# A change to a kernel

A Trainium2 kernel in raw Bass. Each change is traced through the code before it is run; then its result is given, and at the end why.

## The inputs

From the reference program:

~~~python
D_MODEL = 1024
BATCH = 1
SEQ = 256
DEPTH = 2
N_A_LAYERS = DEPTH // 2
N_B_LAYERS = DEPTH - N_A_LAYERS
HEAD_DIM = 64
N_HEADS_A = D_MODEL // HEAD_DIM
WIDTH_A = N_HEADS_A * HEAD_DIM
DECAY_LORA = 64
ICLR_LORA = 64
N_HEADS_B = D_MODEL // HEAD_DIM
WIDTH_B = N_HEADS_B * HEAD_DIM
MOBA_BLOCK = 256
MOBA_TOPK = 3
QUERY_CHUNK = 16
ROPE_THETA = 500000.0
ROPE_DIM = HEAD_DIM // 4
RMS_EPS = 1e-6
GN_EPS = 64e-5
NEG = -1e30
DEPTH_2 = 1
N_META = 16
EPS = 1e-6
BLOCK = 128
D_RNN = D_MODEL
RG_BLOCKS = 8
RG_BS = D_RNN // RG_BLOCKS
CONV_W = 4
RG_C = 8.0
MLA_HEADS = 16
Q_LORA = 384
KV_LORA = 256
QK_NOPE = 64
QK_ROPE = 32
V_DIM = 64
ROPE_BASE = 10000.0
PEER_HEADS = 8
PEER_NKEYS = 128
PEER_EXPERTS = PEER_NKEYS * PEER_NKEYS
PEER_QDIM = 256
PEER_TOPK = 16
IN_SIZES = (D_RNN, D_RNN, Q_LORA, KV_LORA, QK_ROPE, D_MODEL, D_MODEL)
IN_SPLITS = tuple(int(s) for s in np.cumsum(IN_SIZES)[:-1])
D_IN = int(sum(IN_SIZES))
_drawn_inputs = setup_inputs
def setup_inputs(seed=0):
    out = dict(first_inputs(seed))
    for name, value in second_inputs(seed + 1).items():
        if name != "x":
            out[name + "_2"] = value
    return out
def setup_inputs(seed=0):
    import zlib
    import numpy as np
    out = dict(_drawn_inputs(seed))
    spreads = {}
    factors = {'gn_w_a': 3.192,
     'gn_b_a': 3.029,
     'norm_kv': 5.745,
     'k_norm': 6.43,
     'norm_b': 5.958,
     'q_norm_b': 8.0,
     'norm1_g_2': 15.472,
     'rg_ba_2': 64.0,
     'rg_bx_2': 64.0,
     'q_norm_g_2': 34.015,
     'kv_norm_g_2': 41.901,
     'norm2_g_2': 121.979,
     'final_g_2': 183.979,
     'conv_b_2': 8.0}
    for name, (base, spread) in spreads.items():
        noise = np.random.default_rng([zlib.crc32(name.encode()), seed]).standard_normal(out[name].shape)
        drawn = base * np.exp(spread * noise) if base else spread * noise
        out[name] = jnp.asarray(drawn.astype(out[name].dtype))
    for name, factor in factors.items():
        out[name] = (out[name] * factor).astype(out[name].dtype)
    return out
~~~

## The kernel

This version passes the check below. Parts that the changes do not touch are left out, as marked.

~~~python
from contextlib import ExitStack
import numpy as np
import concourse.bass as bass
from concourse import mybir
F32 = mybir.dt.float32
U32 = mybir.dt.uint32
ALU = mybir.AluOpType
ACT = mybir.ActivationFunctionType
AX = mybir.AxisListType
P = 128
D = 1024
KT = D // P
T = 256
NM = 16
S = NM + T
TT = T // P
# ... lines 17 to 31 left out
def weight_slots():
    out = [("lora", 2 * KT * LORA)]
    for name in ("k", "v", "r", "g"):
        out += [((name, half, kp), SLOT) for half in range(2) for kp in range(KT // 2)]
    out += [(("out_a", m), SLOT) for m in range(KT)]
    out += [(("kb", m), SLOT) for m in range(KT)] + [(("qb", m), SLOT) for m in range(KT)]
    out += [(("vb", half, kp), SLOT) for half in range(2) for kp in range(KT // 2)]
    out += [(("gateb", m), SLOT) for m in range(KT)]
# ... lines 40 to 55 left out
CONST_WIDTHS = [
    ("ident", P), ("ones", P), ("iota", TOPK), ("headones", P), ("rotate", P), ("cum_in", P), ("cum_ex", P), ("carry", 2),
# ... lines 58 to 76 left out
def constants():
# ... lines 78 to 90 left out
    put("rotate", rot)
# ... lines 92 to 123 left out
def pack_weights(w):
# ... lines 125 to 135 left out
    def rows(m, half, kp):
        return tiles(m[kp * 2 * P:(kp + 1) * 2 * P, half * 512:(half + 1) * 512])
# ... lines 138 to 143 left out
    wide = {
        "k": a[:, ak:ak + D], "v": a[:, av:av + D], "r": a[:, :D], "g": a[:, ag:ag + D], "vb": kv[:, D:],
    }
    panels = {
        "out_a": w["w_out_a"][0], "kb": kv[:, :D], "qb": wb[:, :D], "gateb": wb[:, D:], "out_b": w["w_out_b"][0],
# ... lines 149 to 154 left out
    for key, width in weight_slots():
        if key == "lora":
            m = np.concatenate([tiles(a[:, D:D + LORA]), tiles(a[:, aad:aad + LORA])], 1)
        elif key[0] == "kr":
            m = tiles(np.tile(kr[:, swap] if key[1] else kr, (1, 4)))
        elif key[0] == "vm":
            m = tiles(ukv_v[:, key[1] * 512:(key[1] + 1) * 512])
        elif key[0] == "qr":
            m = np.concatenate([panel(uq_a, key[1]), panel(uq_b, key[1])], 1)
        elif key[0] in wide:
# ... lines 165 to 171 left out
        self.handle, self.count = handle, 0
# ... lines 173 to 178 left out
class Core:
    def __init__(self, nc, ctx):
# ... lines 181 to 185 left out
        self.banks = [ctx.enter_context(nc.psum_tensor(f"bank{i}", [P, 512], F32)) for i in range(8)]
        self.bank_full = [Signal(self.sem(f"bank{i}_full")) for i in range(8)]
        self.bank_free = [Signal(self.sem(f"bank{i}_free")) for i in range(8)]
        self.slot_loaded = [self.sem(f"slot{i}_loaded") for i in range(RING)]
        self.weights_used = Signal(self.sem("weights_used"))
        self.chain = {e: Signal(self.sem(f"{e}_chain")) for e in ("act", "dve", "pool")}
        self.bank_at = {}
# ... lines 193 to 197 left out
    def sem(self, name):
        return self.ctx.enter_context(self.nc.semaphore(name))
    def counted(self, name):
        return Signal(self.sem(name))
    def sbuf(self, name, width):
        return self.ctx.enter_context(self.nc.sbuf_tensor(name, [P, width], F32))
    def claim(self, pe, key, b=None):
        if b is None:
            b = self.next_bank
            self.next_bank = (b + 1) % 8
        n = self.bank_full[b].count
        if n:
            pe.wait_ge(self.bank_free[b].handle, n)
        self.bank_at[key] = (b, n + 1)
        self.bank_full[b].count += 1
        return self.banks[b]
    def full(self, key):
        return self.bank_full[self.bank_at[key][0]].handle, 1
    def filled(self, eng, key):
        b, n = self.bank_at[key]
        eng.wait_ge(self.bank_full[b].handle, n)
        return self.banks[b]
    def free(self, key):
        return self.bank_free[self.bank_at[key][0]].handle, 1
    def copied(self, eng, key):
        b, n = self.bank_at[key]
        eng.wait_ge(self.bank_free[b].handle, n)
    def weights(self, pe, key):
        n = self.slot_no[key]
        pe.wait_ge(self.slot_loaded[n % RING], 16 * (n // RING + 1))
        return self.ring[n % RING]
    def used_by(self, key, bank_key):
        b, n = self.bank_at[bank_key]
        self.slot_freed[self.slot_no[key]] = (self.bank_full[b].handle, n)
    def used_now(self, key):
        handle, one = self.weights_used.up()
        self.slot_freed[self.slot_no[key]] = (handle, self.weights_used.count)
        return handle, one
# ... lines 236 to 253 left out
def cst_of(g):
    def part(name, a=0, b=None):
        at, w = CONST_AT[name]
        return g.cst[:, at + a:at + (w if b is None else b)]
    return part
# ... lines 259 to 263 left out
def time_mix(nc, core, g):
    claim, full, filled, free, copied, link = core.claim, core.full, core.filled, core.free, core.copied, core.link
# ... lines 266 to 298 left out
    gate_sigmoid, key_squares, norms, scaled = sig("gate_sigmoid"), sig("key_squares"), sig("norms"), sig("scaled")
# ... lines 300 to 302 left out
    with nc.Block() as block:
        @block.tensor
        def _(pe):
# ... lines 306 to 311 left out
            slot = core.weights(pe, "lora")
            for n, name in enumerate(("w", "a")):
                bank = claim(pe, ("lora", name))
                for k in range(KT):
                    pe.wait_ge(mixed.handle, n * KT + k + 1)
                    w = slot[:, (n * KT + k) * LORA:(n * KT + k + 1) * LORA]
                    mm = nc.tensor.matmul(bank[0:LORA, 0:T], w, mix[name][:, k, :], start=k == 0, stop=k == KT - 1)
                mm.then_inc(*full(("lora", name)))
            core.used_by("lora", ("lora", "a"))
# ... lines 321 to 331 left out
            def project(n, name):
                pe.wait_ge(mixed.handle, 2 * KT + n + 1)
                for half in range(2):
                    banks = [claim(pe, (name, t, half)) for t in range(TT)]
                    for kp in range(KT // 2):
                        key = (name, half, kp)
                        slot = core.weights(pe, key)
                        for t in range(TT):
                            for i in range(2):
                                k = 2 * kp + i
                                mm = nc.tensor.matmul(banks[t][:, :], mix[name][:, k, t * P:(t + 1) * P],
                                                      slot[:, i * 512:(i + 1) * 512], start=k == 0, stop=k == KT - 1)
                            if kp == KT // 2 - 1:
                                mm.then_inc(*full((name, t, half)))
                        if kp < KT // 2 - 1:
                            mm.then_inc(*core.used_now(key))
                        else:
                            core.used_by(key, (name, TT - 1, half))
            for n, name in enumerate(("k", "v", "r")):
                project(n, name)
# ... lines 352 to 365 left out
            project(3, "g")
            for t in range(TT):
                for n, (name, src) in enumerate(zip(turn_names, (KK, R, K, A))):
                    pe.wait_ge(scaled.handle, 4 * t + n + 1)
                    for quad in range(2):
                        key = ("turn", name, t, quad)
                        bank = claim(pe, key)
                        for i in range(4):
                            j = 4 * quad + i
                            mm = nc.tensor.transpose(bank[:, i * P:(i + 1) * P], tok(src, t)[:, j * P:(j + 1) * P], cst("ident"))
                        mm.then_inc(*full(key))
            for quad in range(2):
                copied(pe, ("turn", "b", TT - 1, quad))
# ... lines 379 to 471 left out
            for t in range(TT):
                pe.wait_ge(y_ready.handle, t + 1)
                for quad in range(2):
                    key = ("turn", "y", t, quad)
                    bank = claim(pe, key)
                    for i in range(4):
                        j = 4 * quad + i
                        mm = nc.tensor.transpose(bank[:, i * P:(i + 1) * P], tok(A, t)[:, j * P:(j + 1) * P], cst("ident"))
                    mm.then_inc(*full(key))
            for quad in range(2):
                copied(pe, ("turn", "y", TT - 1, quad))
            for m in range(KT):
                key = ("out_a", m)
                slot = core.weights(pe, key)
                bank = claim(pe, key)
                for k in range(KT):
                    mm = nc.tensor.matmul(bank[:, 0:T], slot[:, k * P:(k + 1) * P], kT[:, k, :], start=k == 0, stop=k == KT - 1)
                mm.then_inc(*full(key))
                core.used_by(key, key)
        @block.scalar
        def _(act):
# ... lines 493 to 531 left out
            for half in range(2):
                for t in range(TT):
                    bank = filled(act, ("g", t, half))
                    nc.scalar.activation(tok(G, t)[:, half * 512:(half + 1) * 512], bank[:, :], ACT.Sigmoid)\
                      .then_inc(*gate_sigmoid.up())
# ... lines 537 to 551 left out
            for quad in range(2):
                filled(act, ("turn", "b", TT - 1, quad))
# ... lines 554 to 594 left out
        def _(dve):
# ... lines 596 to 657 left out
            for half in range(2):
                for t in range(TT):
                    key = ("g", t, half)
                    dve.wait_ge(gate_sigmoid.handle, 2 * half + t + 1)
# ... lines 662 to 680 left out
            def prepare(t):
                extra, gate = tok(K, t), tok(G, t)
# ... lines 683 to 689 left out
                lk(nc.vector.tensor_tensor(extra, extra, gate, ALU.mult))
                lk(nc.vector.tensor_tensor(gate, gate, rows[0], ALU.mult))
# ... lines 692 to 716 left out
                    for grp in range(4):
                        at = slice(4 * grp, 4 * grp + 4)
                        if lev < 6:
                            key = ("dx", c, lev, grp)
                            bank = filled(dve, key)
                            nc.vector.copy_predicated(X[:, at, :], level("level", lev), tiles(bank[:, :], P)).then_inc(*free(key))
                        key = ("dt", c, lev, grp)
                        bank = filled(dve, key)
                        nc.vector.copy_predicated(XT[:, at, :], level("level_t", lev), tiles(bank[:, :], P)).then_inc(*free(key))
                    if c == 1 and lev == 2:
                        centre(0)
                    if c == 1 and lev == 4:
                        vary(0)
                    if (c, lev) in ((0, 3), (1, 1)):
                        prepare(1 - c)
                if c == 0:
                    bank = filled(dve, "state")
                    copied(dve, "carry")
                    nc.vector.tensor_tensor(tiles(state, HD), tiles(bank[:, :], HD), head_bcast(carry, KT), ALU.mult)\
                      .then_inc(*state_ready.up())
                    dve.wait_ge(state_ready.handle, 1)
                    dve.sem_inc(*free("state"))
                if c == 1:
                    finish_y(0)
            centre(1)
            vary(1)
            finish_y(1)
            for t in range(TT):
                key = ("turn", "y", t, 0)
                bank = filled(dve, key)
                nc.vector.tensor_copy(turned["y"][:, 0:4, t * P:(t + 1) * P], tiles(bank[:, :], P)).then_inc(*free(key))
            for m in range(KT):
                key = ("out_a", m)
                bank = filled(dve, key)
                nc.vector.tensor_tensor(x[:, m, :], x[:, m, :], bank[:, 0:T], ALU.add).then_inc(*free(key))
        @block.gpsimd
        def _(pool):
            nc.gpsimd.memset(g.eps[:, 0:1], RMS_EPS)
            nc.gpsimd.memset(g.eps[:, 1:2], GN_EPS).then_inc(*g.eps_set.up())
            pool.wait_ge(g.eps_set.handle, 1)
            filled(pool, "ss_a")
            nc.gpsimd.memset(unit[13][LORA:LORA + 1, 0:2 * T], 1.0).then_inc(*ones_set.up())
            pool.wait_ge(ones_set.handle, 1)
            pool.wait_ge(scaled.handle, 1)
            for n in range(2):
                pool.dma_start(rows[n], g.row(3 + n)).then_inc(*g.rows_reloaded.dma())
        @block.sync
        def _(sp):
            for n in range(2):
                at = slice(n * KT * S // 2, (n + 1) * KT * S // 2)
                sp.dma_start(g.res[:, at], g.res_in[:, at]).then_inc(*g.x_loaded[n].dma())
            first = 2 * P
            sp.dma_start(g.cst[:, 0:first], g.cst_in[:, 0:first]).then_inc(*g.ones_loaded.dma())
            sp.dma_start(g.vec, g.vec_in).then_inc(*g.vec_loaded.dma())
            core.load_weights(sp, g.stream, 1)
            sp.dma_start(lora2[0:LORA + 1, :], g.low2_in).then_inc(*g.lora_loaded.dma())
            core.load_weights(sp, g.stream, RING)
            sp.dma_start(g.cst[:, first:], g.cst_in[:, first:]).then_inc(*g.cst_loaded.dma())
            for n in range(3):
                sp.dma_start(rows[n], g.row(n)).then_inc(*g.rows_loaded.dma())
            core.load_weights(sp, g.stream, core.slot_no[("out_a", KT - 1)] + 1 + RING)
def moba(nc, core, g):
    claim, full, filled, free, copied, link = core.claim, core.full, core.filled, core.free, core.copied, core.link
    cst, vec = cst_of(g), vec_of(g)
    unit = [core.arena[:, 2048 * i:2048 * (i + 1)] for i in range(16)]
    x = tiles(g.res, S)[:, :, NM:]
    rstd = g.wide[:, 0:T]
    squares, xn = tiles(unit[15], T), {"kb": tiles(unit[0], T), "qb": tiles(unit[1], T)}
    rotated = {"kb": unit[2], "qb": unit[3]}
    V, gate = unit[4], unit[5]
    raw, sq = {"kb": unit[6], "qb": unit[7]}, {"kb": unit[8], "qb": unit[9]}
    scratch = unit[10]
    PT, SC = core.arena[:, 6 * 2048:9 * 2048], core.arena[:, 12 * 2048:15 * 2048]
    O, OT = unit[10], tiles(unit[11], T)
    row_max, den = g.small[:, 0:2 * H], g.small[:, 2 * H:4 * H]
    W3 = 3 * P
    def sig(name):
        return core.counted("b_" + name)
    normed, k_scaled, q_scaled = sig("normed"), sig("k_scaled"), sig("q_scaled")
    head_squares = {"kb": sig("k_squares"), "qb": sig("q_squares")}
# ... lines 797 to 802 stand in the diff
        @block.tensor
        def _(pe):
            pe.wait_ge(g.squared_b.handle, KT)
            bank = claim(pe, "ss_b")
            for j in range(KT):
                mm = nc.tensor.matmul(bank[:, 0:T], cst("ones"), squares[:, j, :], start=j == 0, stop=j == KT - 1)
            mm.then_inc(*full("ss_b"))
            def project(name, src, p):
                key = (name, "pair", p)
                bank = claim(pe, key)
# ... lines 813 to 819 stand in the diff
                    if m % 2 == 0:
                        mm.then_inc(*core.used_now((name, m)))
                mm.then_inc(*full(key))
                core.used_by((name, 2 * p + 1), key)
            def head_sums(name, p):
                pe.wait_ge(head_squares[name].handle, p + 1)
                key = (name, "sum", p)
                bank = claim(pe, key)
                nc.tensor.matmul(bank[:, :], cst("headones"), pair(sq[name], p), start=True, stop=True).then_inc(*full(key))
            def rotate(name, p):
                pe.wait_ge(scaled[name].handle, p + 1)
                key = (name, "rot", p)
                bank = claim(pe, key)
# ... lines 833 to 841 stand in the diff
                    key = ("vb", half, kp)
                    slot = core.weights(pe, key)
                    for t in range(TT):
                        for i in range(2):
                            k = 2 * kp + i
                            mm = nc.tensor.matmul(banks[t][:, :], xn["kb"][:, k, t * P:(t + 1) * P],
                                                  slot[:, i * 512:(i + 1) * 512], start=k == 0, stop=k == KT - 1)
                        if kp == KT // 2 - 1:
                            mm.then_inc(*full(("vb", t, half)))
                    if kp < KT // 2 - 1:
# ... lines 852 to 865 stand in the diff
                bank = claim(pe, key, h % 3)
                qT, kT = tiles(rotated["qb"], T)[q:q + HD, j, :], tiles(rotated["kb"], T)[q:q + HD, j, :]
                nc.tensor.matmul(bank[:, 0:P], qT[:, 0:P], kT[:, 0:P], start=True, stop=True)
                nc.tensor.matmul(bank[:, P:W3], qT[:, P:T], kT, start=True, stop=True).then_inc(*full(key))
            def turn(h):
                pe.wait_ge(probs.handle, h + 1)
                key = ("pt_b", h)
                bank = claim(pe, key, 3 + h % 2)
                for i in range(3):
                    mm = nc.tensor.transpose(bank[:, i * P:(i + 1) * P], SC[:, h * W3 + i * P:h * W3 + (i + 1) * P], cst("ident"))
                mm.then_inc(*full(key))
            def weigh(h):
                copied(pe, ("pt_b", h))
                key = ("o_b", h // 4)
                if h % 4 == 0:
                    claim(pe, key, 6 + h // 4 % 2)
                bank = core.banks[core.bank_at[key][0]]
                pt = PT[:, h * W3:(h + 1) * W3]
                out = [bank[:, (4 * t + h % 4) * HD:(4 * t + h % 4 + 1) * HD] for t in range(2)]
                v = [V[:, t * D + h * HD:t * D + (h + 1) * HD] for t in range(2)]
                nc.tensor.matmul(out[0], pt[:, 0:P], v[0], start=True, stop=True)
                nc.tensor.matmul(out[1], pt[:, P:2 * P], v[0], start=True, stop=False)
# ... lines 888 to 894 stand in the diff
                        pe.wait_ge(rotated_up.handle, 4 + i // 4 + 1)
# ... lines 896 to 905 stand in the diff
                    for i in range(4):
                        j = 4 * quad + i
                        mm = nc.tensor.transpose(bank[:, i * P:(i + 1) * P], O[:, t * D + j * P:t * D + (j + 1) * P], cst("ident"))
                    mm.then_inc(*full(key))
            copied(pe, ("turn", "o_b", TT - 1, 1))
            for m in range(KT):
                key = ("out_b", m)
                slot = core.weights(pe, key)
                bank = claim(pe, key)
                for k in range(KT):
                    mm = nc.tensor.matmul(bank[:, 0:T], slot[:, k * P:(k + 1) * P], OT[:, k, :], start=k == 0, stop=k == KT - 1)
                mm.then_inc(*full(key))
                core.used_by(key, key)
        @block.scalar
        def _(act):
            bank = filled(act, "ss_b")
            nc.scalar.activation(rstd, bank[:, 0:T], ACT.Sqrt, bias=g.eps[:, 0:1], scale=1.0 / D).then_inc(*free("ss_b"))
            def take(name, p):
                bank = filled(act, (name, "pair", p))
                nc.scalar.activation(pair(sq[name], p), bank[:, :], ACT.Square).then_inc(*head_squares[name].up())
                nc.scalar.activation(pair(raw[name], p), bank[:, :], ACT.Copy).then_inc(*free((name, "pair", p)))
            def root(name, p):
                bank = filled(act, (name, "sum", p))
                nc.scalar.activation(pair(sq[name], p), bank[:, :], ACT.Sqrt, bias=g.eps[:, 0:1], scale=1.0 / HD)\
# ... lines 930 to 947 stand in the diff
                act.wait_ge(masked.handle, h + 1)
                for t in range(2):
                    at = slice(h * W3, h * W3 + P) if t == 0 else slice(h * W3 + P, (h + 1) * W3)
                    n = 2 * h + t
                    ins = nc.scalar.activation(SC[:, at], SC[:, at], ACT.Exp, bias=row_max[:, n:n + 1], scale=MOBA_SCALE,
                                               accum_out=den[:, n:n + 1])
                ins.then_inc(*probs.up())
            def keep(h):
                bank = filled(act, ("pt_b", h))
                nc.scalar.activation(PT[:, h * W3:(h + 1) * W3], bank[:, 0:W3], ACT.Copy).then_inc(*free(("pt_b", h)))
            for i in range(H + 2):
                if i < H:
# ... lines 960 to 965 stand in the diff
        @block.vector
        def _(dve):
            def lk(ins):
                link(dve, "dve", ins)
            copied(dve, "ss_b")
            lk(nc.vector.reciprocal(rstd, rstd))
            for name, gain_of in (("kb", "norm_kv"), ("qb", "norm_b")):
                for j in range(KT):
                    ins = nc.vector.scalar_tensor_tensor(out=xn[name][:, j, :], in0=x[:, j, :], scalar=vec(gain_of, j), in1=rstd,
                                                         op0=ALU.mult, op1=ALU.mult)
                    ins.then_inc(*normed.up())
            def scale(name, p):
                copied(dve, (name, "sum", p))
                lk(nc.vector.reciprocal(pair(sq[name], p), pair(sq[name], p)))
                nc.vector.scalar_tensor_tensor(out=pair(raw[name], p), in0=pair(raw[name], p), scalar=vec(gain[name]),
                                               in1=pair(sq[name], p), op0=ALU.mult, op1=ALU.mult).then_inc(*scaled[name].up())
            def turn(name, p):
                bank = filled(dve, (name, "rot", p))
                cos, sin = (cst(n).unsqueeze(1).to_broadcast([P, 2, T]) for n in ("cos_b", "sin_b"))
                dve.wait_ge(scaled[name].handle, p + 1)
                nc.vector.tensor_tensor(tiles(pair(scratch, p), T), tiles(pair(raw[name], p), T), cos, ALU.mult)
                lk(nc.vector.tensor_tensor(tiles(pair(rotated[name], p), T), tiles(bank[:, :], T), sin, ALU.mult))
                nc.vector.tensor_tensor(pair(rotated[name], p), pair(rotated[name], p), pair(scratch, p), ALU.add)\
# ... lines 989 to 1004 stand in the diff
                for t in range(2):
                    at = slice(0, P) if t == 0 else slice(P, W3)
                    width = P * (t + 1)
                    ins = nc.vector.tensor_tensor_reduce(
                        out=SC[:, h * W3 + at.start:h * W3 + at.stop], in0=bank[:, at], in1=cst("mask_b", t * T, t * T + width),
                        scale=1.0, scalar=-3e38, op0=ALU.add, op1=ALU.max, accum_out=row_max[:, 2 * h + t:2 * h + t + 1])
                ins.then_inc(*free(("s_b", h)))
                copied(dve, ("s_b", h))
                m = row_max[:, 2 * h:2 * h + 2]
                nc.vector.tensor_scalar(m, m, -MOBA_SCALE, None, ALU.mult).then_inc(*masked.up())
            def keep(h):
                bank = filled(dve, ("pt_b", h))
                nc.vector.tensor_copy(PT[:, h * W3:(h + 1) * W3], bank[:, 0:W3]).then_inc(*free(("pt_b", h)))
            def divide(n):
                bank = filled(dve, ("o_b", n))
                dve.wait_ge(probs.handle, 4 * n + 4)
                part = den[:, 8 * n:8 * n + 8]
                lk(nc.vector.reciprocal(part, part))
                for t in range(2):
                    ins = nc.vector.tensor_tensor(
                        tiles(O[:, t * D + 4 * n * HD:t * D + 4 * (n + 1) * HD], HD), tiles(bank[:, t * T:(t + 1) * T], HD),
                        part[:, t::2].unsqueeze(2).to_broadcast([P, 4, HD]), ALU.mult)
                ins.then_inc(*o_ready.up())
                dve.wait_ge(o_ready.handle, n + 1)
                dve.sem_inc(*free(("o_b", n)))
            for i in range(H + 4):
                if i < H:
                    mask(i)
                if 2 <= i < H + 2 and (i - 2) % 2 == 0:
# ... lines 1034 to 1041 stand in the diff
                    nc.vector.tensor_tensor(OT[:, 4 * quad:4 * quad + 4, t * P:(t + 1) * P], tiles(bank[:, :], P), at, ALU.mult)\
                      .then_inc(*free(key))
            for m in range(KT):
                key = ("out_b", m)
                bank = filled(dve, key)
                nc.vector.tensor_tensor(x[:, m, :], x[:, m, :], bank[:, 0:T], ALU.add).then_inc(*free(key))
        @block.sync
        def _(sp):
            core.load_weights(sp, g.stream, core.slot_no[("out_b", KT - 1)] + 1 + RING)
def second_mix(nc, core, g):
    claim, full, filled, free, copied, link = core.claim, core.full, core.filled, core.free, core.copied, core.link
    cst, vec = cst_of(g), vec_of(g)
    taken = [0]
    def carve(width):
        taken[0] += width
        return core.arena[:, taken[0] - width:taken[0]]
    res = tiles(g.res, S)
    x = res[:, :, NM:]
    N1 = tiles(carve(KT * S), S)
    overlay = taken[0]
    T1, XRP, XC, AA, UU, T2 = carve(KT * S), carve(KT * (S + 4)), carve(KT * S), carve(KT * S), carve(KT * S), carve(KT * S)
    XR = tiles(XRP, S + 4)
    CQ, CKV = tiles(carve(QT * T), T), tiles(carve(CT * S), S)
    KN = tiles(carve(KT * S), S)
    VT, VM = carve(TT * D), carve(D)
    QN, QR, KR = carve(KT * T), carve(4 * T), carve(S)
    GR = carve(KT * T)
    PM = core.arena[0:NM, taken[0]:taken[0] + H * T]
    Y, RGW = carve(KT * T), carve(2 * KT * P)
    first_share = [core.arena[:, taken[0] + m * T:taken[0] + (m + 1) * T] for m in range(5)]
    CQ_flat = core.arena[:, overlay + 5 * KT * S + KT * (S + 4):][:, 0:QT * T]
    share = first_share + [CQ_flat[:, m * T:(m + 1) * T] for m in range(3)]
    SGW = [g.wide[:, n * T:(n + 1) * T] for n in range(4)]
    KEYS = (NM + P, S)
    SW = sum(KEYS)
    SC = core.arena[:, overlay:overlay + H * SW]
    PT = core.arena[:, overlay + H * SW:overlay + H * (SW + 3 * P)]
    SG = core.arena[:, overlay + KT * T:overlay + 2 * KT * T]
    ST = core.arena[:, overlay + 2 * KT * T:overlay + 3 * KT * T]
    O, OT = [g.rows[0], g.rows[1]], tiles(QN, T)
    rstd, q_dev, kv_dev = g.wide[:, 0:S], g.wide[:, S:S + T], g.wide[:, S + T:2 * S + T]
    row_max, den = g.small[:, 0:2 * H], g.small[:, 2 * H:4 * H]
    decay, lam_t = g.small[:, 64:72], [g.small[:, 72 + 8 * n:80 + 8 * n] for n in range(5)]
    lam = g.vec[:, VEC_AT["lam"][0]:VEC_AT["lam"][0] + KT]
    def sig(name):
        return core.counted("c_" + name)
    normed, rgw_loaded, lam_exp, lam_in, decay_ready = (
        sig(n) for n in ("normed", "rgw_loaded", "lam_exp", "lam_in", "decay"))
    q_squared, kv_squared, q_normed, kv_normed = sig("q_squared"), sig("kv_squared"), sig("q_normed"), sig("kv_normed")
    padded, convolved, gated, log_decay, tanh_done, one_less, roots, rnn_ready = (
        sig(n) for n in ("padded", "convolved", "gated", "log_decay", "tanh", "one_less", "roots", "rnn"))
    kr_ready, qr_ready, masked, probs, o_ready = sig("kr"), sig("qr"), sig("masked"), sig("probs"), sig("o")
    gate_sigmoid, mixed_ready = sig("gate_sigmoid"), sig("mixed")
    with nc.Block() as block:
        @block.tensor
        def _(pe):
            pe.wait_ge(g.squared_c.handle, KT)
            bank = claim(pe, "ss_c")
            for j in range(KT):
                mm = nc.tensor.matmul(bank[:, 0:S], cst("ones"), g.squares_c[:, j, :], start=j == 0, stop=j == KT - 1)
            mm.then_inc(*full("ss_c"))
            def panel(name, m, src, kt, width, first=0, bank=None, last=True, cols=P, at=0):
                if bank is None:
                    bank = claim(pe, (name, m))
                slot = core.weights(pe, (name, m))
                for k in range(kt):
                    if (name, m) == ("cq", 0):
                        pe.wait_ge(normed.handle, k + 1)
                    mm = nc.tensor.matmul(bank[:, first:first + width], slot[:, at + k * cols:at + (k + 1) * cols], src[:, k, :],
                                          start=k == 0, stop=k == kt - 1)
                return mm
            tokens = N1[:, :, NM:]
            for m in range(QT):
                panel("cq", m, tokens, KT, T).then_inc(*full(("cq", m)))
                core.used_by(("cq", m), ("cq", m))
            for m in range(CT):
                panel("ckv", m, N1, KT, S).then_inc(*full(("ckv", m)))
                core.used_by(("ckv", m), ("ckv", m))
            for m in range(2):
                panel("kr", m, N1, KT, S).then_inc(*full(("kr", m)))
                core.used_by(("kr", m), ("kr", m))
# ... lines 1123 to 1132 left out
            for m in range(KT):
                panel("xr", m, N1, KT, S).then_inc(*full(("xr", m)))
                core.used_by(("xr", m), ("xr", m))
            pe.wait_ge(kv_normed.handle, 1)
            for m in range(KT):
                panel("kn", m, CKV, CT, S).then_inc(*full(("kn", m)))
                core.used_by(("kn", m), ("kn", m))
            parts = ((0, NM), (NM, P), (NM + P, P))
            for half in range(2):
                slot = core.weights(pe, ("vm", half))
                for n, (at, count) in enumerate(parts):
                    key = ("vm", n, half)
                    bank = claim(pe, key)
                    for k in range(CT):
                        mm = nc.tensor.matmul(bank[0:count, :], CKV[:, k, at:at + count], slot[:, k * 512:(k + 1) * 512],
                                              start=k == 0, stop=k == CT - 1)
                    mm.then_inc(*full(key))
                core.used_by(("vm", half), ("vm", 2, half))
# ... lines 1151 to 1159 left out
            for m in range(KT):
                panel("qn", m, CQ, QT, T).then_inc(*full(("qn", m)))
                core.used_by(("qn", m), ("qn", m))
            for m in range(H // 4):
# ... lines 1164 to 1166 left out
                core.used_by(("qr", m), ("qr", m))
            for m in range(KT):
                panel("gr", m, tokens, KT, T).then_inc(*full(("gr", m)))
                core.used_by(("gr", m), ("gr", m))
# ... lines 1171 to 1183 left out
            def turn(h):
# ... lines 1185 to 1194 left out
                bank = core.banks[core.bank_at[key][0]]
# ... lines 1196 to 1199 left out
            def weigh(h):
# ... lines 1201 to 1205 left out
                bank = core.banks[core.bank_at[key][0]]
# ... lines 1207 to 1222 left out
            for i in range(H + 4):
# ... lines 1224 to 1227 left out
                if i >= 4:
# ... lines 1229 to 1231 left out
                    if i % 2 == 0:
                        pe.wait_ge(rnn_ready.handle, 1)
                        panel("rnn", m, tiles(GR, T), KT, T, bank=claim(pe, key, 2)).then_inc(*core.used_now(key))
                    else:
                        panel("gx", m, tokens, KT, T, first=T, bank=core.banks[2]).then_inc(*full(key))
                        core.used_by(("gx", m), key)
            for quad in range(2):
                for t in range(TT):
                    key = ("turn", "o_c", t, quad)
                    pe.wait_ge(o_ready.handle, 2 * (quad + 1))
                    bank = claim(pe, key)
                    for i in range(4):
                        j = 4 * quad + i
# ... lines 1245 to 1247 left out
            for m in range(KT):
                key = ("att", m)
                bank = claim(pe, key)
                panel("att", m, OT, KT, T, bank=bank).then_inc(*core.used_now(key))
                panel("ga", m, tokens, KT, T, first=T, bank=bank).then_inc(*full(key))
                core.used_by(("ga", m), key)
            pe.wait_ge(mixed_ready.handle, KT)
            for m in range(KT):
                panel("mix", m, tiles(Y, T), KT, T).then_inc(*full(("mix", m)))
                core.used_by(("mix", m), ("mix", m))
        @block.scalar
        def _(act):
# ... lines 1260 to 1321 left out
            for i in range(H + 5):
                if 3 <= i < H + 3:
                    keep(i - 3)
                if i >= 6 and i % 2 == 0:
# ... lines 1326 to 1329 left out
                    nc.scalar.activation(SGW[m % 4], bank[:, T:2 * T], ACT.Sigmoid).then_inc(*gate_sigmoid.up())
                if i < H:
                    exps(i)
            for m in range(KT):
                bank = filled(act, ("att", m))
                nc.scalar.activation(SG[:, m * T:(m + 1) * T], bank[:, T:2 * T], ACT.Sigmoid).then_inc(*gate_sigmoid.up())
# ... lines 1336 to 1339 left out
        def _(dve):
# ... lines 1341 to 1350 left out
            banks = [filled(dve, ("kr", m)) for m in range(2)]
            lk(nc.vector.tensor_tensor(AA[:, 0:S], banks[1][:, 0:S], cst("sin_m"), ALU.mult))
            dve.sem_inc(*free(("kr", 1)))
            nc.vector.tensor_tensor(KR, banks[0][:, 0:S], cst("cos_m"), ALU.mult).then_inc(*free(("kr", 0)))
# ... lines 1355 to 1371 left out
            for part in range(2):
                copied(dve, ("xr", 4 * part + 3))
                for k in range(4):
                    for j in range(4 * part, 4 * part + 4):
# ... lines 1376 to 1439 left out
            def divide(n):
                bank = filled(dve, ("o_c", n))
                part = den[:, 8 * n:8 * n + 8]
                lk(nc.vector.reciprocal(part, part))
                for t in range(TT):
                    ins = nc.vector.tensor_tensor(
                        tiles(O[t][:, 4 * n * HD:4 * (n + 1) * HD], HD), tiles(bank[:, t * T:(t + 1) * T], HD),
                        part[:, t::2].unsqueeze(2).to_broadcast([P, 4, HD]), ALU.mult)
# ... lines 1448 to 1450 left out
            for i in range(H + 5):
                if i < H:
                    mask(i)
                if i >= 6 and i % 2 == 0:
                    m = (i - 6) // 2
                    dve.wait_ge(gate_sigmoid.handle, m + 1)
# ... lines 1457 to 1461 left out
            for quad in range(2):
                for t in range(TT):
                    key = ("turn", "o_c", t, quad)
                    bank = filled(dve, key)
                    nc.vector.tensor_copy(OT[:, 4 * quad:4 * quad + 4, t * P:(t + 1) * P], tiles(bank[:, :], P)).then_inc(*free(key))
            for m in range(KT):
                key = ("att", m)
                at = slice(m * T, (m + 1) * T)
                dve.wait_ge(gate_sigmoid.handle, KT + m + 1)
# ... lines 1471 to 1482 left out
def experts(nc, core, g):
    claim, full, filled, free, copied, link = core.claim, core.full, core.filled, core.free, core.copied, core.link
# ... lines 1485 to 1519 left out
    seat, turn_no, before = [], [], []
    order, uses, latest = list(range(len(free_now))), [0] * len(places), [None] * len(places)
    for i in range(N * TOPK):
        if i == TURNED:
            order = [len(free_now)] + order
        if i == LATER:
            order = list(range(len(free_now) + 1, len(places))) + order
# ... lines 1527 to 1556 left out
    with nc.Block() as block:
        @block.tensor
        def _(pe):
# ... lines 1560 to 1568 left out
            def query(m):
                key = ("wq", m)
                slot = core.weights(pe, key)
                bank = take(key)
                for k in range(KT):
                    if m == 0:
                        pe.wait_ge(normed.handle, k + 1)
                    mm = nc.tensor.matmul(bank[:, 0:T], slot[:, k * P:(k + 1) * P], n2[:, k, :], start=k == 0, stop=k == KT - 1)
                mm.then_inc(*full(key))
                core.used_by(key, key)
# ... lines 1579 to 1587 left out
            def turn(name, src, t):
                for quad in range(2):
                    key = ("turn", name, t, quad)
                    bank = take(key)
                    for i in range(4):
                        mm = nc.tensor.transpose(bank[:, i * P:(i + 1) * P], src[:, 4 * quad + i, t * P:(t + 1) * P], cst("ident"))
# ... lines 1594 to 1609 left out
            for n, (h, t) in enumerate(UNITS):
# ... lines 1611 to 1613 left out
                for q in range(PAIRS):
                    for k in (2 * q, 2 * q + 1):
# ... lines 1616 to 1619 left out
                        for b in range(2):
                            mm = nc.tensor.matmul(core.banks[2 * t + b][:, :], diag[i % ND], value_half(i, b),
# ... lines 1622 to 1629 left out
        def _(act):
# ... lines 1631 to 1640 left out
            def turn(name, dst, t):
                for quad in range(2):
                    key = ("turn", name, t, quad)
                    bank = filled(act, key)
                    nc.scalar.activation(dst[:, t * D + quad * 512:t * D + (quad + 1) * 512], bank[:, :], ACT.Copy)\
# ... lines 1646 to 1703 left out
        def _(dve):
# ... lines 1705 to 1761 left out
            def add_up(t):
                dve.wait_ge(used.handle, (t + 1) * HP * TOPK)
                copied(dve, ("turn", "x", t, 1))
                for b in range(2):
                    at = half(R, t)[:, b * 512:(b + 1) * 512]
                    nc.vector.tensor_tensor(at, at, core.banks[2 * t + b][:, :], ALU.add).then_inc(*summed.up())
# ... lines 1768 to 1842 left out
        core = Core(nc, ctx)
# ... lines 1844 to 1897 left out
~~~

## The check

Each version is built for the chip and then run in the instruction-level simulator with its race detector on. The run must end, and the outputs must be finite and agree with the reference within bounds. A version can fail by a data race, a semaphore race, a deadlock, NaN or inf, wrong values, a read of memory that it has not written, or a refusal by the build. The simulator fills memory that was never written with NaN and refuses most reads of bytes that still belong to an earlier tile. The race detector takes semaphore waits and drains, with what follows from them, as order. Queue order serves between TensorE's matmuls and transposes, except in the row-tile case below; on another engine it does not order a compute instruction's write after an earlier compute instruction's read, whatever the distance. It also counts as data races, when nothing orders them, two engines on one PSUM bank and 32-partition quadrant, reads included; two matmuls from different row tiles of one tiling mode into one bank and quadrant; and two Pool instructions in which different Q7 cores both read or both write the same 16 partitions, the cores being counted from each operand's start partition. A wait on an engine's compute instruction covers its earlier compute instructions. Most reads of SBUF or PSUM bytes last written under another tensor's name are refused, padding included.

## Change 1, to the kernel above

~~~diff
--- before.py
+++ after.py
@@ -797,6 +797,7 @@
     scaled = {"kb": k_scaled, "qb": q_scaled}
     rotated_up, gate_sigmoid, masked, probs, o_ready = sig("rotated"), sig("gate_sigmoid"), sig("masked"), sig("probs"), sig("o")
     gain = {"kb": "k_norm", "qb": "q_norm"}
+    GATE_AT = list(range(13)) + [14, 16, 17]
     def pair(ap, p):
         return ap[:, p * 512:(p + 1) * 512]
     with nc.Block() as block:
@@ -813,7 +814,7 @@
                 for m in (2 * p, 2 * p + 1):
                     slot = core.weights(pe, (name, m))
                     for k in range(KT):
-                        if m == 0 and name != "gateb":
+                        if m == 0:
                             pe.wait_ge(normed.handle, (KT if name == "qb" else 0) + k + 1)
                         mm = nc.tensor.matmul(bank[:, (m % 2) * T:(m % 2 + 1) * T], slot[:, k * P:(k + 1) * P], src[:, k, :],
                                               start=k == 0, stop=k == KT - 1)
@@ -833,9 +834,13 @@
                 nc.tensor.matmul(bank[:, :], cst("rotate"), pair(raw[name], p), start=True, stop=True).then_inc(*full(key))
             for p in range(4):
                 project("kb", xn["kb"], p)
+                if p:
+                    head_sums("kb", p - 1)
             for p in range(4):
                 project("qb", xn["qb"], p)
-                head_sums("kb", p)
+                head_sums(*(("qb", p - 1) if p else ("kb", 3)))
+                if p:
+                    rotate("kb", p - 1)
             for half in range(2):
                 banks = [claim(pe, ("vb", t, half)) for t in range(TT)]
                 for kp in range(KT // 2):
@@ -852,14 +857,26 @@
                         mm.then_inc(*core.used_now(key))
                     else:
                         core.used_by(key, ("vb", TT - 1, half))
-                for p in range(4):
-                    if half == 0:
-                        head_sums("qb", p)
-                    else:
-                        rotate("kb", p)
-            for p in range(4):
-                project("gateb", xn["qb"], p)
-                rotate("qb", p)
+                    if (half, kp) == (0, 1):
+                        head_sums("qb", 3)
+                        rotate("kb", 3)
+                    elif (half, kp) in ((0, 2), (0, 3), (1, 0), (1, 1)):
+                        rotate("qb", 2 * half + kp - (0 if half else 2))
+            def gate_part(n):
+                p, m, part = n // 4, n // 2, n % 2
+                key = ("gateb", "pair", p)
+                if n % 4 == 0:
+                    claim(pe, key, 5)
+                bank = core.banks[core.bank_at[key][0]]
+                slot = core.weights(pe, ("gateb", m))
+                for k in range(part * KT // 2, (part + 1) * KT // 2):
+                    mm = nc.tensor.matmul(bank[:, (m % 2) * T:(m % 2 + 1) * T], slot[:, k * P:(k + 1) * P], xn["qb"][:, k, :],
+                                          start=k == 0, stop=k == KT - 1)
+                if n % 4 == 1:
+                    mm.then_inc(*core.used_now(("gateb", m)))
+                if n % 4 == 3:
+                    mm.then_inc(*full(key))
+                    core.used_by(("gateb", m), key)
             def scores(h):
                 j, q = h // 2, HD * (h % 2)
                 key = ("s_b", h)
@@ -888,7 +905,7 @@
                 mm = nc.tensor.matmul(out[1], pt[:, 2 * P:W3], v[1], start=False, stop=True)
                 if h % 4 == 3:
                     mm.then_inc(*full(key))
-            copied(pe, ("vb", 1, 1))
+            part = 0
             for i in range(H + 3):
                 if i < H:
                     if i % 4 == 0:
@@ -896,10 +913,15 @@
                     scores(i)
                 if 2 <= i < H + 2:
                     turn(i - 2)
+                if i == 3:
+                    copied(pe, ("vb", 1, 1))
                 if i >= 3:
                     weigh(i - 3)
-            for t in range(TT):
-                for quad in range(2):
+                if i in GATE_AT:
+                    gate_part(part)
+                    part += 1
+            for quad in range(2):
+                for t in range(TT):
                     key = ("turn", "o_b", t, quad)
                     pe.wait_ge(o_ready.handle, 2 * (quad + 1))
                     bank = claim(pe, key)
@@ -930,18 +952,18 @@
                   .then_inc(*free((name, "sum", p)))
             for p in range(4):
                 take("kb", p)
+                if p:
+                    root("kb", p - 1)
             for p in range(4):
                 take("qb", p)
-                root("kb", p)
+                root(*(("qb", p - 1) if p else ("kb", 3)))
+            root("qb", 3)
             for half in range(2):
                 for t in range(TT):
                     bank = filled(act, ("vb", t, half))
                     nc.scalar.activation(V[:, t * D + half * 512:t * D + (half + 1) * 512], bank[:, :], ACT.Copy)\
                       .then_inc(*free(("vb", t, half)))
-                if half == 0:
-                    for p in range(4):
-                        root("qb", p)
-            for p in range(4):
+            def open_gate(p):
                 bank = filled(act, ("gateb", "pair", p))
                 nc.scalar.activation(pair(gate, p), bank[:, :], ACT.Sigmoid).then_inc(*gate_sigmoid.up())
             def exps(h):
@@ -960,6 +982,9 @@
                     exps(i)
                 if i >= 2 and (i - 2) % 2:
                     keep(i - 2)
+                if i in (4, 8, 12):
+                    open_gate(i // 4 - 1)
+            open_gate(3)
             for m in range(KT):
                 copied(act, ("out_b", m))
                 nc.scalar.activation(g.squares_c[:, m, :], tiles(g.res, S)[:, m, :], ACT.Square).then_inc(*g.squared_c.up())
@@ -989,16 +1014,16 @@
                   .then_inc(*rotated_up.up())
                 dve.wait_ge(rotated_up.handle, rotated_up.count)
                 dve.sem_inc(*free((name, "rot", p)))
+            def weigh_gate(p):
+                dve.wait_ge(gate_sigmoid.handle, p + 1)
+                bank = filled(dve, ("gateb", "pair", p))
+                nc.vector.tensor_tensor(pair(gate, p), bank[:, :], pair(gate, p), ALU.mult).then_inc(*free(("gateb", "pair", p)))
             for p in range(4):
                 scale("kb", p)
             for p in range(4):
                 scale("qb", p)
-            for p in range(4):
                 turn("kb", p)
             for p in range(4):
-                dve.wait_ge(gate_sigmoid.handle, p + 1)
-                bank = filled(dve, ("gateb", "pair", p))
-                nc.vector.tensor_tensor(pair(gate, p), bank[:, :], pair(gate, p), ALU.mult).then_inc(*free(("gateb", "pair", p)))
                 turn("qb", p)
             def mask(h):
                 bank = filled(dve, ("s_b", h))
@@ -1034,8 +1059,11 @@
                     keep(i - 2)
                 if i >= 4 and (i - 4) % 4 == 3:
                     divide((i - 4) // 4)
-            for t in range(TT):
-                for quad in range(2):
+                if i in (5, 9, 13):
+                    weigh_gate(i // 4 - 1)
+            weigh_gate(3)
+            for quad in range(2):
+                for t in range(TT):
                     key = ("turn", "o_b", t, quad)
                     bank = filled(dve, key)
                     at = tiles(gate, T)[:, 4 * quad:4 * quad + 4, t * P:(t + 1) * P]
~~~

### Trace

1. Hunks in order.
 - `GATE_AT` is a new list: 0 to 12, then 14, 16, 17.
 - PE `project`: the normed wait loses its `name != "gateb"` test.
 - PE schedule: `head_sums` lags `project` by one pair, and `rotate("kb")` moves into the qb loop. `head_sums("qb", 3)`, `rotate("kb", 3)` and all `rotate("qb")` move inside the vb loop.
 - PE `gate_part(n)` replaces the gateb projection: bank 5, half a panel per call.
 - PE head loop: `copied(("vb",1,1))` moves to i == 3, and gate parts are added at `GATE_AT`. The o_b turn loops swap t and quad.
 - ACT: the roots are re-staggered. `open_gate(p)` runs at i = 4, 8, 12 and after the loop.
 - DVE: `turn("kb", p)` is interleaved with `scale("qb", p)`. `weigh_gate(p)` runs at i = 5, 9, 13 and after the loop. The o_b turn loops are swapped.

2. Normed wait. `project` is now called only for kb and qb, so the dropped test changes nothing there. The gate parts have no normed wait, but PE already passed `normed >= 2*KT` in `project("qb", ..., 0)`, which covers `xn["qb"]`. Closed.

3. Rotating banks, numbering the claims from ss_b = 0: k0=1, k1=2, sk0=3, k2=4, sk1=5, k3=6, sk2=7, q0=8, sk3=9, q1=10, sq0=11, rk0=12, q2=13, sq1=14, rk1=15, q3=16, sq2=17, rk2=18, vb=19 and 20, sq3=21, rk3=22, rq0=23, rq1=24, vb=25 and 26, rq2=27, rq3=28. Each claim waits for the one eight earlier. Could one of them block? Claim 24 needs q3, freed by ACT `take("qb", 3)`. Claim 26 needs rk2, freed by DVE `turn("kb", 2)`, whose predecessors are `scale("qb", 0..2)`. Those need roots that ACT issues after `take("qb", 3)` at the latest. Claims 27 and 28 need the half 0 vb banks, which ACT copies after `root("qb", 3)`; that root needs sq3 = 21, issued before. No cycle.

4. Are all rotations issued? (0,1) gives rk3. (0,2) gives 2-2 = 0, (0,3) gives 1, (1,0) gives 2 and (1,1) gives 3 for qb. Four each, once. `rotated_up` still counts kb 0..3, then qb 0..3, so the PE wait `4 + i // 4 + 1` keeps its meaning.

5. V read. `weigh(0)` runs at i = 3, and `copied(pe, ("vb", 1, 1))` stands just before it. That is ACT's last V copy, and the wait covers the earlier ones. Closed.

6. Gate accumulation. For n = 0, 1: m = 0, k 0..3 then 4..7, columns 0:256. For n = 2, 3: m = 1, columns 256:512. The `start` of m = 1 clears the bank's bits, as the Trainium skill's PSUM page describes, but m = 0 is finished by then and its data stays. Other matmuls between two parts use banks 0-4, 6 and 7. `used_now` fires at n % 4 == 1 for even m, and `used_by` is recorded at n % 4 == 3 for odd m. The weight order gateb 0..7 matches the stream. The arithmetic is sound.

7. Slot times. Parts 0..12 fall at i = 0..12, part 13 at i = 14, part 14 at i = 16, part 15 at i = 17. Claims of bank 5 (n % 4 == 0) fall at i = 0, 4, 8, 12. Full increments fall at i = 3, 7, 11, 17.

8. Does bank 5 get released in time? `claim` reads `n = self.bank_full[b].count` and issues `pe.wait_ge(self.bank_free[b].handle, n)`. Let c be the count of bank 5 before the gates. At i = 0 the claim waits for c and makes the count c+1. At i = 4, `gate_part(4)` claims pair 1 and waits for `bank_free[5] >= c+1`. Each use of the bank has one free increment, so value c+1 can come only from pair 0's free.

9. Who gives pair 0's free? ACT `open_gate` increments only `gate_sigmoid`. The free is in DVE `weigh_gate(0)`: `.then_inc(*free(("gateb", "pair", p)))`. It is called under `if i in (5, 9, 13): weigh_gate(i // 4 - 1)`, and 5 // 4 - 1 = 0, so it runs in DVE iteration 5.

10. What stands before it on DVE? Iteration 5 begins with `if i < H: mask(i)`, thus `mask(5)`, whose first line is `bank = filled(dve, ("s_b", h))`. That waits for the full increment of s_b 5 in bank 5 % 3 = 2. It comes from PE `scores(5)`, the only producer of that key.

11. Where is `scores(5)` on PE? In PE iteration 5. PE iteration 4 is `scores(4)`, `turn(2)`, `weigh(1)`, then `gate_part(4)` with the wait of step 8. PE therefore waits for DVE iteration 5's end, while DVE waits for PE iteration 5's start. Could bank 2's full count satisfy `filled` early? The value for s_b 5 is its own claim's number and each claim increments once, so no.

12. Could PE get past on another reading? A semaphore wait on PE's queue holds what follows, and the pull-ahead in the TensorE page concerns only weight loads, not matmuls. DVE is a strict FIFO. The cycle does not depend on timing: it is closed at the first group and would recur at i = 8 against 9 and at i = 12 against 13.

13. Does anything up to that point fail sooner? ACT `open_gate(0)` at i = 4 needs pair 0 full, given at PE i = 3, so it passes. `keep(0)` writes PT columns 0:384 in unit 6, where `raw["kb"]` lay. It follows PE's `turn(0)`, after the wait `rotated_up >= 5`, so DVE's kb reads are done. The `rotate("kb")` matmuls have completed too, since DVE consumed their banks. PT for head 5 would reach unit 7's first 256 columns, whose last readers belong to qb pair 0, also covered by 5. Writes to `gate` in unit 5 meet no older reader in the lines printed for this block.

14. Remaining places, briefly. The tail's swapped loops use the same order on PE and DVE, (quad, t), and PE's last `copied(("turn", "o_b", TT-1, 1))` is still the last one turned. `weigh_gate(3)` precedes its readers on DVE. That part is not reached.

15. Weighing: the only fault found is the cyclic wait between PE's bank 5 claim at i = 4 and DVE's `weigh_gate(0)` placed behind `mask(5)`. It is certain on every schedule, and no race before it was found. The forecast is a deadlock in the moba block.

Verdict before the run: it deadlocks (chance of passing: 3 in 100).

### Result

The version deadlocked.

~~~text
DeadlockException: Deadlock detected!
simulate(): machine quiescent with 22 timeline(s) still parked — deadlock:
  core 0 I-2926: parked on SemWait { wait: SyncWait { sync_type: semaphore, id: 113, ant_name: Some("bank5_free"), wait_mode: sem_ge_imm, wait_value: Some(36), wait_reg: None }, receive_overhead_ns: 12 }
  core 0 I-3324: parked on SemWait { wait: SyncWait { sync_type: semaphore, id: 164, ant_name: Some("b_masked"), wait_mode: sem_ge_imm, wait_value: Some(6), wait_reg: None }, receive_overhead_ns: 8 }
[cut]
~~~

## Trying a fix

Step 11 found it: `bank5_free` at 36 (c = 35) is PE's pair 1 claim; `b_masked` at 6 is ACT's `exps(5)`, starved by `mask(5)`. Each release must precede the next mask. Likewise, `weigh_gate(3)` lost the DVE wait that covered its product's reader.

~~~diff
--- before.py
+++ after.py
@@ -1060,7 +1060,8 @@
                 if i >= 4 and (i - 4) % 4 == 3:
                     divide((i - 4) // 4)
-                if i in (5, 9, 13):
+                if i in (4, 8, 12):
                     weigh_gate(i // 4 - 1)
             weigh_gate(3)
+            copied(dve, ("gateb", "pair", 3))
             for quad in range(2):
                 for t in range(TT):
~~~

At i = 4, 8, 12 DVE needs only the sigmoid that ACT issues after `exps(i)`, with `mask(i)` already done, and a pair filled at PE i = 3, 7, 11, so all three cycles open. The added `copied` orders pair 3's product before the quad 1 read, whichever bank the turns get. It waits on DVE's own earlier increment and cannot block. A race hidden behind the deadlock remains the main risk. Chance of passing: 88 in 100.

The patched version passed the check.

The run confirms the cure: at i = 4, 8, 12 the release no longer stands behind the next mask. It was not run on a chip. "Each release must precede the next mask" holds for pairs 0 to 2, as long as bank 5 is claimed again at i = 4, 8 and 12; pair 3's release follows the loop. Ahead of each of the three releases DVE also runs `keep(i - 2)`, which "needs only the sigmoid" left out; it needs PE's `turn(i - 2)`, which stands before the claim, so the cycles still open. The added `copied` is not proven: no run tested it alone, and a claim of bank 5 by one of the first three turns would already give that order; left-out claims decide.

## Why change 1 failed

The rule comes from the code: semaphore waits, taken with the program order of each engine, must not form a cycle. Before the change, the gate pairs were projected into rotating banks and weighed ahead of the head loop, so no release stood behind a mask. The debugging page of the Trainium skill lists unsatisfiable waits as a cause of hangs, so a chip would hang too (not run).

The trace in hindsight. The forecast was right, and steps 8 to 11 decided it. Recounted, the 29 rotating claims (numbered 0 to 28), the gate parts, the claims of bank 5 and the full increments of step 7 hold. The parked wait on `b_masked` bears out step 3, since it shows that the head loop was reached. The recurrence at i = 8 against 9 and at 12 against 13 follows from the code but was not run. Step 14 notes only program order for `weigh_gate(3)`; it does not ask which wait covers the write.

To carry over. When work is interleaved into a loop shared by several engines and reuses a buffer, such as one PSUM bank, compare the iteration of each reclaim with the iteration of the release, and check whether anything ahead of the release on its engine needs, directly or through another engine, work behind the reclaim.
